# Start-up of the modulation products: one weight block loaded in two halves, the ScalarE square-root table brought in early, filler matmuls removed

A Trainium2 kernel in raw Bass, reviewed for correctness before it was run.

## The reference

~~~python
import jax, jax.numpy as jnp
from jax import lax
import numpy as np
D_MODEL = 1024
BATCH = 1
SEQ = 512
DEPTH = 1
HEAD_DIM = 64
N_HEADS_NSA = 8
N_KV_NSA = 2
GROUP_NSA = N_HEADS_NSA // N_KV_NSA
N_HEADS_DIL = 8
ROPE_THETA = 500000.0
ROPE_DIM = HEAD_DIM // 4
CMP_BLOCK = 32
CMP_STRIDE = 16
CMP_HIDDEN = 256
SLC_BLOCK = 64
SLC_TOPK = 16
WIN_NSA = 512
DIL_CONFIGS = ((128, 1), (512, 4), (2048, 16))
BAND_BLOCK = 128
SLC_CHUNK = 64
N_EXPERTS = 32
TOP_K = 4
D_FF = D_MODEL
SWIGLU_LIMIT = 7.0
SWIGLU_ALPHA = 1.702
RMS_EPS = 1e-6
NEG_INF = -1e30
FORCE_SCORE = 1e9
Q_NSA = N_HEADS_NSA * HEAD_DIM
KV_NSA = N_KV_NSA * HEAD_DIM
Q_DIL = N_HEADS_DIL * HEAD_DIM
MIX_WIDTH = Q_NSA + Q_DIL
IN_WIDTHS = (Q_NSA, KV_NSA, KV_NSA, KV_NSA, KV_NSA, KV_NSA, KV_NSA, 3 * N_HEADS_NSA, Q_DIL, Q_DIL, Q_DIL)
IN_WIDTH = sum(IN_WIDTHS)
IN_SPLITS = tuple(int(s) for s in np.cumsum(IN_WIDTHS)[:-1])
SCALE = HEAD_DIM ** -0.5
kernel_name = "hybrid_nsa_dilated_moe_layer"
def rms_norm(x, g):
    xf = x.astype(jnp.float32)
    y = xf * lax.rsqrt(jnp.mean(xf * xf, axis=-1, keepdims=True) + RMS_EPS)
    return (y * g.astype(jnp.float32)).astype(x.dtype)
def rope_partial(x, positions):
    half = ROPE_DIM // 2
    inv = ROPE_THETA ** (-jnp.arange(half, dtype=jnp.float32) / half)
    ang = positions.astype(jnp.float32)[..., None] * inv
    cos = jnp.cos(ang)[:, :, None, :]
    sin = jnp.sin(ang)[:, :, None, :]
    xr = x[..., :ROPE_DIM].astype(jnp.float32)
    x1, x2 = xr[..., :half], xr[..., half:]
    rot = jnp.concatenate([x1 * cos - x2 * sin, x2 * cos + x1 * sin], axis=-1).astype(x.dtype)
    return jnp.concatenate([rot, x[..., ROPE_DIM:]], axis=-1)
def band_attention(q, k, v, max_dist):
    B, Hk, R, L, hd = q.shape
    blk = BAND_BLOCK
    n_prev = -(-max_dist // blk)
    nb = -(-L // blk)
    pad = nb * blk - L
    qb = jnp.pad(q, ((0, 0), (0, 0), (0, 0), (0, pad), (0, 0))).reshape(B, Hk, R, nb, blk, hd)
    kv_pad = ((0, 0), (0, 0), (n_prev * blk, pad), (0, 0))
    kb = jnp.pad(k, kv_pad).reshape(B, Hk, nb + n_prev, blk, hd)
    vb = jnp.pad(v, kv_pad).reshape(B, Hk, nb + n_prev, blk, hd)
    kseg = jnp.concatenate([kb[:, :, i:i + nb] for i in range(n_prev + 1)], axis=3)
    vseg = jnp.concatenate([vb[:, :, i:i + nb] for i in range(n_prev + 1)], axis=3)
    s = jnp.einsum("bhrnqd,bhnkd->bhrnqk", qb, kseg, preferred_element_type=jnp.float32) * SCALE
    start = jnp.arange(nb)[:, None, None] * blk
    qpos = start + jnp.arange(blk)[None, :, None]
    kpos = start - n_prev * blk + jnp.arange((n_prev + 1) * blk)[None, None, :]
    dist = qpos - kpos
    mask = (dist >= 0) & (dist <= max_dist) & (kpos >= 0)
    s = jnp.where(mask, s, NEG_INF)
    lse = jax.nn.logsumexp(s, axis=-1, keepdims=True)
    p = jnp.exp(s - lse).astype(v.dtype)
    o = jnp.einsum("bhrnqk,bhnkd->bhrnqd", p, vseg).reshape(B, Hk, R, nb * blk, hd)[:, :, :, :L]
    lse = lse.reshape(B, Hk, R, nb * blk)[:, :, :, :L]
    return o, lse
def dilated_attention(q, k, v):
    B, S, H, hd = q.shape
    outs, lses = [], []
    for window, dil in DIL_CONFIGS:
        m = S // dil
        def split(t):
            return t.reshape(B, m, dil, H, hd).transpose(0, 3, 2, 1, 4).reshape(B, H * dil, m, hd)
        o, lse = band_attention(split(q)[:, :, None], split(k), split(v), window // dil)
        outs.append(o[:, :, 0].reshape(B, H, dil, m, hd).transpose(0, 3, 2, 1, 4).reshape(B, S, H, hd))
        lses.append(lse[:, :, 0].reshape(B, H, dil, m).transpose(0, 3, 2, 1).reshape(B, S, H))
    w = jax.nn.softmax(jnp.stack(lses, axis=0), axis=0)
    return jnp.einsum("cbsh,cbshd->bshd", w.astype(q.dtype), jnp.stack(outs, axis=0))
def nsa_attention(q, k_cmp, v_cmp, k_slc, v_slc, k_win, v_win, gates, positions,
                  cmp_pos, w_ck1, w_ck2, w_cv1, w_cv2):
    B, S, Hq, hd = q.shape
    Hk, R = N_KV_NSA, GROUP_NSA
    t = jnp.arange(S)
    def heads_q(a):
        return a.reshape(B, S, Hk, R, hd).transpose(0, 2, 3, 1, 4)
    def heads_kv(a):
        return a.transpose(0, 2, 1, 3)
    n16 = S // CMP_STRIDE
    n_cmp = n16 - 1
    def compress(a, w1, w2):
        seg = heads_kv(a).reshape(B, Hk, n16, CMP_STRIDE, hd)
        blocks = jnp.concatenate([seg[:, :, :-1], seg[:, :, 1:]], axis=3) + cmp_pos
        hid = jax.nn.gelu(blocks.reshape(B, Hk, n_cmp, CMP_BLOCK * hd) @ w1)
        return hid @ w2
    kc = compress(k_cmp, w_ck1, w_ck2)
    vc = compress(v_cmp, w_cv1, w_cv2)
    q_raw = heads_q(q)
    s_c = jnp.einsum("bhrqd,bhcd->bhrqc", q_raw, kc, preferred_element_type=jnp.float32) * SCALE
    c_idx = jnp.arange(n_cmp)
    valid_c = (c_idx[None, :] * CMP_STRIDE + CMP_BLOCK - 1) <= t[:, None]
    p_c = jax.nn.softmax(jnp.where(valid_c, s_c, NEG_INF), axis=-1) * valid_c
    o_cmp = jnp.einsum("bhrqc,bhcd->bhrqd", p_c.astype(vc.dtype), vc)
    n_slc = S // SLC_BLOCK
    j_idx = jnp.arange(n_slc)
    cs = c_idx * CMP_STRIDE
    js = j_idx * SLC_BLOCK
    ov = jnp.clip(jnp.minimum(cs[:, None] + CMP_BLOCK, js[None, :] + SLC_BLOCK)
                  - jnp.maximum(cs[:, None], js[None, :]), 0, None).astype(jnp.float32) / CMP_BLOCK
    p_slc = jnp.einsum("bhqc,cj->bhqj", p_c.sum(axis=2), ov)
    cur = t // SLC_BLOCK
    valid_s = j_idx[None, :] <= cur[:, None]
    forced = (j_idx[None, :] == 0) | (j_idx[None, :] == cur[:, None]) | (j_idx[None, :] == cur[:, None] - 1)
    score = jnp.where(forced, FORCE_SCORE, jnp.where(valid_s, p_slc, -1.0))
    k_sel = min(SLC_TOPK, n_slc)
    _, sel = lax.top_k(score, k_sel)
    q_rot = heads_q(rope_partial(q, positions))
    kb = heads_kv(rope_partial(k_slc, positions)).reshape(B, Hk, n_slc, SLC_BLOCK, hd)
    vb = heads_kv(v_slc).reshape(B, Hk, n_slc, SLC_BLOCK, hd)
    nc = S // SLC_CHUNK
    q_chunks = q_rot.reshape(B, Hk, R, nc, SLC_CHUNK, hd).transpose(3, 0, 1, 2, 4, 5)
    sel_chunks = sel.reshape(B, Hk, nc, SLC_CHUNK, k_sel).transpose(2, 0, 1, 3, 4)
    t_chunks = t.reshape(nc, SLC_CHUNK)
    def one_chunk(args):
        qc, ic, tc = args
        flat = ic.reshape(B, Hk, SLC_CHUNK * k_sel)[..., None, None]
        kg = jnp.take_along_axis(kb, flat, axis=2).reshape(B, Hk, SLC_CHUNK, k_sel * SLC_BLOCK, hd)
        vg = jnp.take_along_axis(vb, flat, axis=2).reshape(B, Hk, SLC_CHUNK, k_sel * SLC_BLOCK, hd)
        kpos = (ic[..., None] * SLC_BLOCK + jnp.arange(SLC_BLOCK)).reshape(B, Hk, SLC_CHUNK, k_sel * SLC_BLOCK)
        s = jnp.einsum("bhrcd,bhckd->bhrck", qc, kg, preferred_element_type=jnp.float32) * SCALE
        mask = (kpos <= tc[:, None])[:, :, None]
        p = jax.nn.softmax(jnp.where(mask, s, NEG_INF), axis=-1)
        return jnp.einsum("bhrck,bhckd->bhrcd", p.astype(vg.dtype), vg)
    o_slc = lax.map(one_chunk, (q_chunks, sel_chunks, t_chunks))
    o_slc = o_slc.transpose(1, 2, 3, 0, 4, 5).reshape(B, Hk, R, S, hd)
    o_win, _ = band_attention(q_rot, heads_kv(rope_partial(k_win, positions)), heads_kv(v_win), WIN_NSA - 1)
    g = jax.nn.sigmoid(gates.reshape(B, S, Hk, R, 3).transpose(0, 2, 3, 1, 4))
    o = g[..., 0:1] * o_cmp + g[..., 1:2] * o_slc + g[..., 2:3] * o_win
    return o.transpose(0, 3, 1, 2, 4).reshape(B, S, Q_NSA)
def mixing(h, positions, w_in, cmp_pos, w_ck1, w_ck2, w_cv1, w_cv2, g_out_nsa, g_out_dil, w_o):
    B, S, _ = h.shape
    proj = h @ w_in
    q_a, kc, vc, ks, vs, kw, vw, gts, q_b, k_b, v_b = jnp.split(proj, IN_SPLITS, axis=-1)
    kvh = lambda a: a.reshape(B, S, N_KV_NSA, HEAD_DIM)
    o_a = nsa_attention(q_a.reshape(B, S, N_HEADS_NSA, HEAD_DIM), kvh(kc), kvh(vc), kvh(ks), kvh(vs),
                        kvh(kw), kvh(vw), gts.reshape(B, S, N_HEADS_NSA, 3), positions,
                        cmp_pos, w_ck1, w_ck2, w_cv1, w_cv2)
    dh = lambda a: a.reshape(B, S, N_HEADS_DIL, HEAD_DIM)
    o_b = dilated_attention(rope_partial(dh(q_b), positions), rope_partial(dh(k_b), positions), dh(v_b))
    o_b = o_b.reshape(B, S, Q_DIL)
    y = jnp.concatenate([rms_norm(o_a, g_out_nsa), rms_norm(o_b, g_out_dil)], axis=-1)
    return y @ w_o
def clamped_swiglu(u):
    x_glu, x_lin = u[..., ::2], u[..., 1::2]
    x_glu = jnp.minimum(x_glu, SWIGLU_LIMIT)
    x_lin = jnp.clip(x_lin, -SWIGLU_LIMIT, SWIGLU_LIMIT)
    return x_glu * jax.nn.sigmoid(SWIGLU_ALPHA * x_glu) * (x_lin + 1)
def moe(h, w_router, b_router, w_up, b_up, w_down, b_down):
    B, S, D = h.shape
    hf = h.reshape(B * S, D)
    logits = (hf @ w_router + b_router).astype(jnp.float32)
    top_val, top_idx = lax.top_k(logits, TOP_K)
    gate = jax.nn.softmax(top_val, axis=-1)
    flat_e = top_idx.reshape(-1)
    order = jnp.argsort(flat_e)
    e_sorted = flat_e[order]
    tok = order // TOP_K
    g_sorted = gate.reshape(-1)[order]
    group_sizes = jnp.zeros((N_EXPERTS,), jnp.int32).at[flat_e].add(1)
    xs = hf[tok]
    up = lax.ragged_dot(xs, w_up, group_sizes) + b_up[e_sorted]
    down = lax.ragged_dot(clamped_swiglu(up), w_down, group_sizes) + b_down[e_sorted]
    out = jnp.zeros_like(hf).at[tok].add(down * g_sorted[:, None].astype(down.dtype))
    return out.reshape(B, S, D)
def setup_inputs(seed: int = 0) -> dict:
    key = jax.random.key(seed)
    ks = jax.random.split(key, 26)
    f32 = jnp.float32
    L = DEPTH
    def nrm(k, shape, scale):
        return jax.random.normal(k, shape, f32) * scale
    def gain(k, shape):
        return 1.0 + 0.05 * jax.random.normal(k, shape, f32)
    start = jax.random.randint(ks[2], (BATCH, 1), 0, 2048, jnp.int32)
    return {
        "x": nrm(ks[0], (BATCH, SEQ, D_MODEL), 1.0),
        "c": nrm(ks[1], (BATCH, D_MODEL), 1.0),
        "positions": start + jnp.arange(SEQ, dtype=jnp.int32)[None, :],
        "w_ada": nrm(ks[3], (L, D_MODEL, 6 * D_MODEL), D_MODEL ** -0.5),
        "b_ada": nrm(ks[4], (L, 6 * D_MODEL), 0.02),
        "g_pre_mix": gain(ks[5], (L, D_MODEL)),
        "g_post_mix": gain(ks[6], (L, D_MODEL)),
        "g_pre_ffn": gain(ks[7], (L, D_MODEL)),
        "g_post_ffn": gain(ks[8], (L, D_MODEL)),
        "w_in": nrm(ks[9], (L, D_MODEL, IN_WIDTH), D_MODEL ** -0.5),
        "cmp_pos": nrm(ks[10], (L, CMP_BLOCK, HEAD_DIM), 0.1),
        "w_cmp_k1": nrm(ks[11], (L, CMP_BLOCK * HEAD_DIM, CMP_HIDDEN), (CMP_BLOCK * HEAD_DIM) ** -0.5),
        "w_cmp_k2": nrm(ks[12], (L, CMP_HIDDEN, HEAD_DIM), CMP_HIDDEN ** -0.5),
        "w_cmp_v1": nrm(ks[13], (L, CMP_BLOCK * HEAD_DIM, CMP_HIDDEN), (CMP_BLOCK * HEAD_DIM) ** -0.5),
        "w_cmp_v2": nrm(ks[14], (L, CMP_HIDDEN, HEAD_DIM), CMP_HIDDEN ** -0.5),
        "g_out_nsa": gain(ks[15], (L, Q_NSA)),
        "g_out_dil": gain(ks[16], (L, Q_DIL)),
        "w_o": nrm(ks[17], (L, MIX_WIDTH, D_MODEL), MIX_WIDTH ** -0.5),
        "w_router": nrm(ks[18], (L, D_MODEL, N_EXPERTS), D_MODEL ** -0.5),
        "b_router": nrm(ks[19], (L, N_EXPERTS), 0.01),
        "w_up": nrm(ks[20], (L, N_EXPERTS, D_MODEL, 2 * D_FF), D_MODEL ** -0.5),
        "b_up": nrm(ks[21], (L, N_EXPERTS, 2 * D_FF), 0.02),
        "w_down": nrm(ks[22], (L, N_EXPERTS, D_FF, D_MODEL), D_FF ** -0.5),
        "b_down": nrm(ks[23], (L, N_EXPERTS, D_MODEL), 0.02),
    }
def reference(x, c, positions, w_ada, b_ada, g_pre_mix, g_post_mix, g_pre_ffn, g_post_ffn,
              w_in, cmp_pos, w_cmp_k1, w_cmp_k2, w_cmp_v1, w_cmp_v2, g_out_nsa, g_out_dil, w_o,
              w_router, b_router, w_up, b_up, w_down, b_down):
    for l in range(DEPTH):
        mod = jax.nn.silu(c) @ w_ada[l] + b_ada[l]
        sh_m, sc_m, gt_m, sh_f, sc_f, gt_f = [m[:, None, :] for m in jnp.split(mod, 6, axis=-1)]
        h = rms_norm(x, g_pre_mix[l]) * (1 + sc_m) + sh_m
        y = mixing(h, positions, w_in[l], cmp_pos[l], w_cmp_k1[l], w_cmp_k2[l], w_cmp_v1[l], w_cmp_v2[l],
                   g_out_nsa[l], g_out_dil[l], w_o[l])
        x = x + gt_m * rms_norm(y, g_post_mix[l])
        h = rms_norm(x, g_pre_ffn[l]) * (1 + sc_f) + sh_f
        y = moe(h, w_router[l], b_router[l], w_up[l], b_up[l], w_down[l], b_down[l])
        x = x + gt_f * rms_norm(y, g_post_ffn[l])
    return x
_drawn_inputs = setup_inputs
def setup_inputs(seed=0):
    import zlib
    import numpy as np
    out = dict(_drawn_inputs(seed))
    spreads = {}
    factors = {'b_up': 6.024, 'b_down': 8.0}
    for name, (base, spread) in spreads.items():
        noise = np.random.default_rng([zlib.crc32(name.encode()), seed]).standard_normal(out[name].shape)
        drawn = base * np.exp(spread * noise) if base else spread * noise
        out[name] = __import__('jax').numpy.asarray(drawn.astype(out[name].dtype))
    for name, factor in factors.items():
        out[name] = (out[name] * factor).astype(out[name].dtype)
    return out
~~~

## The kernel before

This version passed the check below.

Parts that the change does not touch are left out, as marked.

~~~python
from contextlib import ExitStack
import numpy as np
import concourse.bass as bass
from concourse import mybir
ALU = mybir.AluOpType
ACT = mybir.ActivationFunctionType
AX = mybir.AxisListType
F32 = mybir.dt.float32
BF16 = mybir.dt.bfloat16
I32 = mybir.dt.int32
U32 = mybir.dt.uint32
P = 128
SEQ = 512
D = 1024
NT = SEQ // P
KT = D // P
HD = 64
N_EXP = 32
TOP_K = 4
DFF = 1024
EPS = 1e-6
NEG = -1e30
SLOTS = 32
TILE = 4096
LIMIT = 7.0
ALPHA = 1.702
N_SLC, N_WIN, N_DIL = 0, 1, 2
MAGIC = 12582912.0
MAX_CH = 104
N_CYC = 10
N_PART = 4 * N_CYC + 2
C_ID, C_QUART, C_SEL4, C_KEEP = 0, 128, 129, 130
C_TRI, C_LOGM, C_CM, C_CV, C_US, C_INVF = 130, 258, 770, 898, 1026, 1154
C_PCOL, C_TOK, C_KEYC, C_THIRD, C_ORD, C_SPLIT, C_KEYR, C_I96, C_LESS, C_RANK, C_FOLD, C_ALL = 1163, 1164, 1165, 1166, 1167, 1168, 1169, 1201, 1306, 1308, 1340, 1372
def part_of_ranks():
# ... lines 36 to 39 left out
    for x, rank in enumerate(rank_at):
        cycle, n = divmod(x - 1, 3)
        start[rank] = 4 * cycle + (1, 2, 4)[n] if x else 0
        split[rank] = x > 0 and n == 0 and cycle < N_CYC
    return start, split
def rank_of_slots():
# ... lines 46 to 83 left out
def hybrid_layer(nc, a, out):
# ... lines 85 to 93 left out
    tokens = nc.inline_tensor(np.tile(np.arange(SEQ, dtype=np.float32), (SLOTS, 1)), name="token_numbers").ap()
    xn2_d = nc.dram_tensor("xn2_rows", (4 * SEQ, D // 4), F32).ap()
    x2_d = nc.dram_tensor("x2_rows", (SEQ, D), F32).ap()
    acc_d = nc.dram_tensor("token_sums", (SEQ, D), F32).ap()
    bias_d = nc.dram_tensor("bias_parts", (N_EXP, 36, D // 4), BF16).ap()
    halves = acc_d.rearrange("s (h n) -> (s h) n", h=2)
    gbf_d = nc.dram_tensor("gain_row", (P, D), F32).ap()
    mod_d = nc.dram_tensor("mod_rows", (2, D), F32).ap()
    with ExitStack() as ctx:
        W_ALL = 53200
        arena = ctx.enter_context(nc.sbuf_tensor("arena", [P, W_ALL], F32))
        ps = ctx.enter_context(nc.psum_tensor("ps", [P, 8, 512], F32))
        def sem(name):
            return ctx.enter_context(nc.semaphore(name))
# ... lines 108 to 124 left out
        PRE_AT, KEEP_AT = 10 * TILE, 12 * TILE
        stage = [take(0, NT, 512), take(2048, NT, 512)]
        xn = take(0, NT, D)
        cvec, ctmp = take(0, KT), take(KT, 3, KT)
        kdup = take(4096, NT, 6, 2, HD)
        ring = [take(8192, 4096), take(12288, 4096), take(20480, 4096), take(28672, 4096)]
# ... lines 131 to 164 left out
        MOE_AT = cur[0]
# ... lines 166 to 189 left out
        V_AT = cur[0]
# ... lines 191 to 200 left out
        ROUTE_AT = PRE_AT + TILE
        CF_AT = ROUTE_AT - (C_PCOL - C_KEEP)
# ... lines 203 to 211 left out
        R_AT = cur[0]
# ... lines 213 to 235 left out
        before_pos = [take(R_AT + 1024 + 22 * n, N_PART + 2, parts=32, dt=BF16) for n in range(2)]
        n_b = [take(R_AT + 1068 + 64 * n, P, parts=32, dt=BF16) for n in range(2)]
        xgT_words, turned_words = [v.rearrange("p k s -> p (k s)") for v in (xgT, turned)]
        flat_e, over = [xgT_words[:, P * n:P * (n + 1)].rearrange("p (i e) -> p i e", e=32) for n in range(2)]
        off, jump, first_n = [turned_words[:, 32 * n:32 * (n + 1)] for n in range(3)]
        prod = take(R_AT + 1280, 16, 32)
        flatk, chunk_of, slot_of = [take(R_AT + 1792 + 16 * n, 16) for n in range(3)]
        gsum, fold_of = take(R_AT + 1848, NT), take(R_AT + 2112, 16)
        in_slot_tok = xgT_words.bitcast(BF16).rearrange("p (n s) -> p n s", s=SLOTS)
        gate_left = take(R_AT + 2096, 16)
        picked = xg_in[0:32, 0:NT * MAX_CH // 2].bitcast(BF16).rearrange("p (i c) -> p i c", c=MAX_CH)
        FIN_AT = 0 * TILE
        acc_in, gained_y = take(FIN_AT, NT, D), take(FIN_AT + TILE, NT, D)
        result, squared = take(FIN_AT + 2 * TILE, NT, D), take(FIN_AT + 3 * TILE, D)
        x2fin, gbf_fin = take(FIN_AT + 4 * TILE, NT, D), take(FIN_AT + 5 * TILE, D)
        last_slots, last_y = take(FIN_AT + 3 * TILE + D, SEQ), take(FIN_AT + 3 * TILE + D + SEQ, D // 4)
        token_row = take(FIN_AT + 3 * TILE + 2 * D, SEQ, parts=SLOTS)
        last_row = take(FIN_AT + 3 * TILE + 3 * D, 1, parts=SLOTS)
        y_ps = [ps[:, i // 2:8:2, 256 * (i % 2):256 * (i % 2) + 256] for i in range(NT)]
        FIN_ORDER = (0, 2, 3, 1)
        def by_quarter(row):
            return row.rearrange("p (g n) -> p g n", g=4)
        RING = [(("ada", 0), 0), (("ada", 2), 2), (("in", 0), 1), (("ada", 1), 0), (("ada", 3), 2), (("ada", 4), 0),
                (("in", 1), 2), (("ada", 5), 0), (("ada", 6), 1), (("in", 2), 0), (("ada", 7), 1), (("in", 3), 2),
                (("ada", 8), 3), (("in", 4), 1), (("ada", 9), 0), (("ada", 10), 3), (("ada", 11), 0), (("c1", 0), 2),
                (("in", 5), 0), (("wo", 0), 0), (("wo", 1), 1)]
        ADA_AT = {m: n for n, m in enumerate((0, 2, 1, 3, 4, 5, 6, 7, 8, 9, 10, 11))}
        at_ring = {item: n for n, (item, slot) in enumerate(RING)}
        IN_COLS = [(0, 512), (512, 1024), (1024, 1304), (1304, 1816), (1816, 2328), (2328, 2840)]
        def ring_view(n):
            (kind, m), slot = RING[n]
            v = ring[slot]
            if kind == "c1":
                return v.rearrange("p (m n) -> p m n", n=256)
            w = IN_COLS[m][1] - IN_COLS[m][0] if kind == "in" else 512
            return v[:, 0:KT * w].rearrange("p (k n) -> p k n", n=w)
        def before_in_slot(n):
            return [k for k in range(n) if RING[k][1] == RING[n][1]]
        ROWS = [((0, 0), (1, 1)), ((2, 0),), ((3, 0),)]
        units = [(ty, pr, rows) for pr in range(4) for ty in (N_SLC, N_WIN) for rows in ROWS] + \
                [(N_DIL, pr, rows) for pr in range(4, 8) for rows in ROWS]
        def width(u):
            return P * sum(i + 1 for i, _ in units[u][2])
        def span(i, at):
            return slice(P * at, P * (at + i + 1))
        def stat(u, i):
            ty, pr, _ = units[u]
            return 2 * (i + 4 * (pr - 4) + 32 if ty == N_DIL else i + 4 * ty + 8 * pr)
        UNITS, DIL_U = len(units), 24
        def pair_end(pr):
            return 6 * (pr + 1) if pr < 4 else DIL_U + 3 * (pr - 3)
        pair_last = {pair_end(pr) - 1: pr for pr in range(8)}
        consts_in, x_in, vec_in, c_in, pos_in, bias_in, wr_in, wv_in = [
            sem(n) for n in ("consts_in", "x_in", "vec_in", "c_in", "pos_in", "bias_in", "wr_in",
                               "wv_in")]
        ring_in = [sem("ring_in0"), sem("ring_in1"), sem("ring_in2"), sem("ring_in3")]
        ada_ps, gb_sb = [sem(n) for n in ("ada_ps", "gb_sb")]
        row_turn = sem("row_turn")
        mod_copied, mod_out, mod_in = sem("mod_copied"), sem("mod_out"), sem("mod_in")
        bconst, repl_ready, bias_split, bias_out = [sem(n) for n in ("bconst", "repl_ready", "bias_split", "bias_out")]
        vt_ps, vt_sb, row_sb, modc_ps, modc_sb = [sem(n) for n in ("vt_ps", "vt_sb", "row_sb", "modc_ps", "modc_sb")]
        chain = sem("dve_chain")
        silu_e, silu_ready, trig_in, trig_ready = [sem(n) for n in ("silu_e", "silu_ready", "trig_in", "trig_ready")]
        sumsq, ms_ready, root_ready = [sem(n) for n in ("sumsq", "ms_ready", "root_ready")]
        xn_ready, tile_tr, ev_dve, ev_act = [sem(n) for n in ("xn_ready", "tile_tr", "ev_dve", "ev_act")]
        pj_ps, pj_ev, roped, tg_ps, tg_ev, ab_ready = [
            sem(n) for n in ("pj_ps", "pj_ev", "roped", "tg_ps", "tg_ev", "ab_ready")]
        blk_ready, hid_u, gel_in, gel_out, hid_ready, hid_tr, hid_sb, cv_ps, cv_sb = [
            sem(n) for n in ("blk_ready", "hid_u", "gel_in", "gel_out", "hid_ready", "hid_tr",
                             "hid_sb", "cv_ps", "cv_sb")]
        sc_ps, sc_in, sc_exp, pc_ready, pc_tr, pc_sb = [
            sem(n) for n in ("sc_ps", "sc_in", "sc_exp", "pc_ready", "pc_tr", "pc_sb")]
        qk_done, neg_ready, exp_done, scl_ready, scaled_act, scaled_pool = [
            sem(n) for n in ("qk_done", "neg_ready", "exp_done", "scl_ready", "scaled_act", "scaled_pool")]
        tr_done, pt_dve, pv_done, o_ev, o_sq = [
            sem(n) for n in ("tr_done", "pt_dve", "pv_done", "o_ev", "o_sq")]
        sq_added, osum_ps, orstd_ready, y_nsa, y_sum, yg_ready = [
            sem(n) for n in ("sq_added", "osum_ps", "orstd_ready", "y_nsa", "y_sum", "yg_ready")]
        diag_ready, diag_ps, wo_ps, x2_ready, x2_out, xn2_out, logit_ps, mask_ready, count_ps, ctab_ready = [
            sem(n) for n in ("diag_ready", "diag_ps", "wo_ps", "x2_ready", "x2_out", "xn2_out", "logit_ps",
                             "mask_ready", "count_ps", "ctab_ready")]
        gx_in, gx_out = sem("gx_in"), sem("gx_out")
        tile_in = [[sem(f"tile_in{par}{n}") for n in range(6)] for par in range(2)]
        tile_used = [sem(f"tile_used{n}") for n in range(6)]
# ... lines 320 to 322 left out
        SCALED, FIRST_IN, ABOVE, AT_RANK, LATER, TABLES, GATES, PLACES = 1, 2, 3, 4, 5, 6, 7, 8
        FIRST_OUT, RANK, POS, OFF, LISTS = 1, 2, 3, 4, 5
# ... lines 325 to 332 left out
        FILLED = 16
        POOL_GAINS = 2
        BIT_STEPS, SLOT_STEPS = 4, 9
# ... lines 336 to 341 left out
        PJ = {n: NT * n for n in range(6)}
        def pj_bank(t):
            return 4 + t if t < NT else t % 2
        GROUPS = [("qraw", j) for j in range(4)] + [("qrot", j) for j in range(4)] + \
# ... lines 346 to 348 left out
        NORM_X, NORM_O = range(2)
        SQ_X, SQ_ALL = 4, 4 + 3 * NT
# ... lines 351 to 354 left out
        NORM_ALL = 2 + 2 * NT
        ORD, NCH, FIRST = 0, N_PART, 2 * N_PART
        UP_ORDER = [(0, 0), (1, 0), (0, 1), (1, 1), (0, 2), (0, 3), (1, 2), (1, 3)]
        TILE_H, TILE_2 = 0, 8
        BCONST, ONES = 18, 2
        GAIN_BANK = [2, 2, 6, 6]
        TURN_BANK = [4, 5, 6, 7, 0, 1, 0, 1]
        PE_ADA = 4
        block = ctx.enter_context(nc.Block())
        @block.sync
        def _(sp):
# ... lines 366 to 376 left out
            def load_table():
                sp.dma_start(cf, consts[:, C_KEEP:C_ALL]).then_inc(pos_in, 16)
                sp.dma_start(posi[:, :], pos_d.rearrange("a (i p) -> p (a i)", p=P),
                             allow_slow_non_contiguous=True).then_inc(pos_in, 16)
            def load_rows():
                by_place = a["b_ada"][:, 3 * D:5 * D].rearrange("l (z p j) -> p (l z) j", z=2, p=P)
                sp.dma_start(vp[:, 0:2, :], by_place, allow_slow_non_contiguous=True).then_inc(wr_in, 16)
                sp.dma_start(vp[:, 2, :], a["g_pre_ffn"].rearrange("l (p j) -> p (l j)", p=P),
                             allow_slow_non_contiguous=True).then_inc(wr_in, 16)
                sp.dma_start(brow[:, :], a["b_router"].broadcast_to([P, 32])).then_inc(wr_in, 16)
            def slot_used(n):
                kind, m = RING[n][0]
                done, count = {"ada": (ada_ps if m < PE_ADA else row_sb, ADA_AT.get(m, 0) + 1), "in": (pj_ps, NT * (m + 1)), "c1": (hid_u, 1),
                               "wo": (wo_ps, 2 * (2 * NT - 1 + m))}[kind]
                sp.wait_ge(done, count)
            for n, ((kind, m), slot) in enumerate(RING):
                if before_in_slot(n):
                    slot_used(before_in_slot(n)[-1])
                if kind == "ada":
                    src = w_ada[:, :, m * 512:(m + 1) * 512]
                elif kind == "in":
                    src = w_in[:, :, IN_COLS[m][0]:IN_COLS[m][1]]
                elif kind == "c1":
                    src = w_c1[0]
                else:
                    src = w_o[:, :, m * 512:(m + 1) * 512]
                sp.dma_start(ring_view(n), src).then_inc(ring_in[slot], 16)
                if (kind, m) == ("ada", 3):
                    load_table()
                if (kind, m) == ("in", 1):
                    load_rows()
                    for dup in range(2):
                        sp.dma_start(w2k[:, :, dup, :], a["w_cmp_k2"][0].rearrange("(j p) d -> p j d", p=P))\
                          .then_inc(wr_in, 16)
                    sp.dma_start(w2v[:, :, :], a["w_cmp_v2"][0].rearrange("(j p) d -> p j d", p=P)).then_inc(wr_in, 16)
                    sp.dma_start(wr[:, :, :], a["w_router"][0].rearrange("(p k) e -> p k e", p=P)).then_inc(wr_in, 16)
                if (kind, m) == ("in", 5):
                    sp.wait_ge(gb_sb, 2)
                    sp.dma_start(gbf_d, gbf).then_inc(gbf_out, 16)
                if (kind, m) == ("ada", 11):
                    sp.wait_ge(bias_out, 96)
                    sp.wait_ge(row_sb, ADA_AT[10] + 1)
                    sp.dma_start(wv_half[0], w_c1[1][:, 0:8, :]).then_inc(wv_in, 16)
                if (kind, m) == ("ada", 10):
                    sp.wait_ge(tg_ps, at_group[("dup", 5)] + 1)
                    sp.dma_start(wv_half[1], w_c1[1][:, 8:16, :]).then_inc(wv_in, 16)
            def load_tile(n, par, e):
                part = w_up[n] if n < 4 else w_dn[n - 4]
                src = part[:, bass.ds(e, 1)] if not isinstance(e, int) else part[:, e:e + 1]
                sp.dma_start(take((6 * (1 - par) + n) * TILE, TILE), src.rearrange("p e n -> p (e n)"))\
                  .then_inc(tile_in[par][n], 16)
            def load_bias(b4, e):
                src = bias_d[bass.ds(e, 1)] if not isinstance(e, int) else bias_d[e:e + 1]
                sp.dma_start(biasw[0:36, b4, :], src.rearrange("e r n -> (e r) n")).then_inc(biasw_in[b4], 16)
            sp.wait_ge(bconst, BCONST)
            fill = halves.rearrange("(r p) n -> p r n", p=P)
# ... lines 433 to 439 left out
            for i in range(NT):
# ... lines 441 to 454 left out
                if i == NT - 2:
                    slot_used(at_ring[("wo", 0)])
                    load_tile(2, 1, 1)
                    slot_used(at_ring[("wo", 1)])
                    load_tile(3, 1, 1)
            def of_place(table, q, lo, hi):
# ... lines 461 to 477 left out
            load_tile(5, 0, 0)
            def load_expert(q, done, par, slot):
                e = of_place(ORD, q, 0, N_EXP - 1)
                used = of_place(FIRST, done, 1, MAX_CH)
                if par:
                    load_bias(slot, e)
                for n in (0, 1):
                    sp.wait_ge(tile_used[n], used)
# ... lines 486 to 490 left out
                for n in (4, 5):
                    sp.wait_ge(tile_used[n], used)
                    if not par and n == 4:
                        load_bias(slot, e)
                    load_tile(n, par, e)
            with sp.Fori(0, N_CYC) as cyc:
# ... lines 497 to 514 left out
        def _(pool):
            pool.wait_ge(ring_in[0], 32)
            pool.dma_start(bias_f[:, 0:512], a["b_up"][0].rearrange("e (h n) -> (e h) n", h=4)).then_inc(bias_in, 16)
            pool.dma_start(bias_f[:, 512:768], a["b_down"][0].rearrange("e (h n) -> (e h) n", h=4)).then_inc(bias_in, 16)
# ... lines 519 to 629 left out
                pool.wait_ge(gathered, c * 16 + 48)
                pool.sem_inc(turn, 1)
                pool.tensor_copy(idxg, gidx_all[:, bass.ds(c + 3, 1)]).then_inc(idx_moved, 1)
                pool.wait_ge(idx_moved, c + 1)
                pool.wait_ge(xg_turned, c + 3)
                pool.sem_inc(turn, 1)
                gather(idxg)
                add_rows(c)
            pool.wait_ge(x2_back, 16)
            for i in range(POOL_GAINS):
                pool.wait_ge(row_sums, i + 1)
                pool.tensor_tensor(gained_y[:, i, :], acc_in[:, i, :], gbf_fin, ALU.mult).then_inc(gain_ready, 1)
        @block.scalar
        def _(act_e):
            def root(norm):
                act_e.wait_ge(ms_ready, norm + 1)
                act_e.activation(st[:, 2, :], st[:, 1, :], ACT.Sqrt).then_inc(root_ready, 1)
                if norm == NORM_O:
                    act_e.wait_ge(orstd_ready, 1)
            junk = pbuf[:, 3, :]
            def square(src, col, before):
                act_e.activation(junk, src, ACT.Square, accum_out=st[:, 0, col:col + 1]).then_inc(sumsq, 1)
                act_e.wait_ge(sumsq, before + 1)
            act_e.wait_ge(c_in, 16)
            act_e.activation(ctmp[:, 0, :], cvec, ACT.Exp, scale=-1.0).then_inc(silu_e, 1)
            act_e.wait_ge(silu_ready, 1)
            act_e.wait_ge(x_in, 16 * NT)
            for i in range(NT):
                act_e.activation(xn[:, i, :], xs[:, i, :], ACT.Square, accum_out=st[:, 0, i:i + 1])\
                    .then_inc(sumsq, 1)
            root(NORM_X)
            for half in range(2):
                act_e.wait_ge(ab_ready, half + 1)
                for kt in (4 * half + 1, 4 * half + 3):
                    act_e.wait_ge(tile_tr, TILE_H + kt + 1)
                    act_e.activation(hT[:, kt, :], ps[:, TURN_BANK[kt], :], ACT.Identity, bias=ab1[:, 8 + kt:9 + kt],
                                     scale=ab1[:, kt:kt + 1]).then_inc(ev_act, 1)
            def proj_evac(n):
                for i in range(NT):
                    t = PJ[n] + i
                    b = ps[:, pj_bank(t), :]
                    if n == 3 and i >= 2:
                        mod_part(6 + i)
                    if n == 4:
                        gelu(i)
                    act_e.wait_ge(pj_ps, t + 1)
                    if n == 0 or n == 3 or n == 4:
                        if i == 0 and n == 3:
                            act_e.wait_ge(tg_ps, at_group[("qrot", 3)] + 1)
                        if i == 0 and n == 4:
                            act_e.wait_ge(tg_ps, at_group[("kwin", 1)] + 1)
                        act_e.activation(stage[1 if n == 4 else 0][:, i, :], b, ACT.Copy).then_inc(pj_ev, 1)
                    elif n == 1:
# ... lines 683 to 764 left out
            def root_of(k, col):
                act_e.wait_ge(ms_ready, k)
                act_e.activation(st[:, 2, col:col + 1], st[:, 1, col:col + 1], ACT.Sqrt).then_inc(root_ready, 1)
            for i in range(NT):
                for n in range(2):
                    t = 2 * i + n
                    half = yrow[i % 2][:, 512 * n:512 * (n + 1)]
                    act_e.wait_ge(wo_ps, 2 * t + 1)
                    if i >= 2 and n == 0:
                        act_e.wait_ge(xn2_out, 16 * (i - 1))
                    act_e.activation(half, ps[:, t % 2 * 2, :], ACT.Copy, scale=orstd[:, i:i + 1]).then_inc(y_nsa, 1)
# ... lines 776 to 806 left out
            with act_e.Fori(0, total - 1) as c:
# ... lines 808 to 815 left out
                sigmoids(c + 1)
            act_e.activation(fin[:, 16:17], gk[:, 0, 0:1], ACT.Sqrt)
            for i in range(NT):
                act_e.wait_ge(row_sums, i + 1)
                act_e.activation(squared, acc_in[:, i, :], ACT.Square, accum_out=fin[:, i:i + 1]).then_inc(sumsq, 1)
                act_e.wait_ge(sumsq, SQ_ALL + i + 1)
            act_e.wait_ge(ms_ready, NORM_ALL + 1)
            act_e.activation(fin[:, 8:12], fin[:, 0:4], ACT.Sqrt, scale=1.0 / D, bias=fin[:, 19:20])
            act_e.activation(fin[:, 4:8], fin[:, 0:4], ACT.Identity, scale=1.0 / D, bias=fin[:, 19:20])\
                .then_inc(root_ready, 1)
        @block.vector
        def _(v):
# ... lines 828 to 857 left out
            v.wait_ge(silu_e, 1)
            link(v.tensor_scalar(ctmp[:, 1, :], ctmp[:, 0, :], 1.0, None, ALU.add))
            link(v.reciprocal(ctmp[:, 2, :], ctmp[:, 1, :]))
            link(v.tensor_tensor(c_act, cvec, ctmp[:, 2, :], ALU.mult))
            v.tensor_copy(silu_c, bc(c_act, 2, 32)).then_inc(silu_ready, 1)
            v.wait_ge(vt_ps, 1)
            link(v.tensor_copy(vt, ps[:, 7, 0:88]))
            v.tensor_copy(posT, ps[:, 7, 128:144]).then_inc(vt_sb, 1)
            def ada_rows(n):
# ... lines 867 to 870 left out
                if n < PE_ADA:
                    v.wait_ge(ada_ps, at + 1)
                    v.tensor_copy(row, ps[:, 2, :]).then_inc(row_sb, 1)
                    return
                at = at_ring[("ada", n)]
                v.wait_ge(ring_in[RING[at][1]], 16 * (len(before_in_slot(at)) + 1))
                w = ring_view(at)
                link(v.tensor_scalar(row, w[:, 0, :], c_act[:, 0:1], None, ALU.mult))
                for j in range(1, KT):
# ... lines 880 to 926 left out
            def rope(view, n, heads_n):
                x1, x2 = view[:, :, :, 0:8], view[:, :, :, 8:16]
                cos, sin = bc(trig[:, 1], 2, heads_n), bc(trig[:, 0], 2, heads_n)
                tb = [rope_t[:, m, 0:NT * heads_n * 8].rearrange("p (i h d) -> p i h d", i=NT, h=heads_n)
                      for m in range(4)]
                for dst, src, w in ((0, x1, cos), (1, x2, sin), (2, x2, cos), (3, x1, sin)):
                    ins = v.tensor_tensor(tb[dst], src, w, ALU.mult)
                link(ins)
                v.tensor_tensor(x1, tb[0], tb[1], ALU.subtract)
                v.tensor_tensor(x2, tb[2], tb[3], ALU.add).then_inc(roped, 1)
                v.wait_ge(roped, n)
            def group_evac(g):
                kind, j = GROUPS[g]
                v.wait_ge(tg_ps, g + 1)
                b = ps[:, 4 + g % 4, :]
                if kind in ("qraw", "qrot", "qdil"):
                    dst = {"qraw": qraw, "qrot": qrot, "qdil": qdil}[kind][:, j, :]
                    v.tensor_scalar(dst, b, HD ** -0.5, None, ALU.mult).then_inc(tg_ev, 1)
                elif kind == "dup" and j < 4:
                    if j == 0:
                        v.wait_ge(bias_out, 96)
                    v.tensor_copy(kc[0:HD, j, :], b[0:HD, :])
                    v.tensor_copy(kc[HD:P, j, 0:SEQ - 1], b[HD:P, 1:SEQ]).then_inc(tg_ev, 1)
                else:
                    dst = kslc[:, j - 4, :] if kind == "dup" else kwin[:, j, :] if kind == "kwin" else kdil[:, j, :]
                    v.tensor_copy(dst, b).then_inc(tg_ev, 1)
            def heads_of(buf):
# ... lines 954 to 988 left out
            for q in range(4):
                src = bass.AP(kc.tensor, kc.offset + q * SEQ, [[kc.ap[0][0], P], [2, 16], [16, 31]])
                ins = v.tensor_tensor(blk[:, :, q, 0:31], src, bc(posT, 2, 31), ALU.add)
            ins.then_inc(blk_ready, 1)
            v.wait_ge(pj_ev, PJ[3] + NT)
# ... lines 994 to 1023 left out
            for g in range(2):
                src = bc(hps[:, :, 64 + 32 * g:96 + 32 * g], 2, 4)
                ins = v.tensor_copy(hidv[:, :, g], src)
            ins.then_inc(hid_sb, 1)
            v.wait_ge(cv_ps, 1)
# ... lines 1029 to 1135 left out
            def route(i):
# ... lines 1137 to 1147 left out
                link(v.tensor_tensor(mine, bc(const(C_I96, 32), 1, TOP_K), bc(eidx[:, i, :], 2, 32), ALU.is_equal))
                with nc.allow_low_precision("sums of zeros and ones are exact"):
                    v.tensor_reduce(maskb[:, i, :], mine.rearrange("p k e -> p e k"), AX.X, ALU.add)\
                        .then_inc(mask_ready, 1)
# ... lines 1152 to 1264 left out
            BASE = links[0]
            PER = 5
# ... lines 1267 to 1321 left out
            tstep(v.tensor_tensor(half, r, r, ALU.mult))
            tstep(v.tensor_tensor(half, half, ms, ALU.mult))
            tstep(v.tensor_scalar(half, half, -0.5, 1.5, ALU.mult, ALU.add))
            tstep(v.tensor_tensor(r, r, half, ALU.mult))
            for i in FIN_ORDER:
                if i < POOL_GAINS:
                    v.wait_ge(gain_ready, i + 1)
                v.wait_ge(x2_in[i], 16)
                v.scalar_tensor_tensor(out=result[:, i, :], in0=gained_y[:, i, :], scalar=r[:, i:i + 1],
                                       in1=x2fin[:, i, :], op0=ALU.mult, op1=ALU.add).then_inc(fin_dve, 1)
        @block.tensor
        def _(pe):
            pe.wait_ge(consts_in, 16)
            pe.wait_ge(vec_in, 16 * 8)
            pe.transpose(ps[:, 7, 0:88], vr, ident[0:88, 0:88])
            pe.transpose(ps[:, 7, 128:144], cposr, ident[0:16, 0:16]).then_inc(vt_ps, 1)
            def idle_products(n):
                for _ in range(n):
                    pe.matmul(ps[:, 0, 0:P], ident, ident, start=True, stop=True)
            idle_products(9)
            pe.wait_ge(silu_ready, 1)
            def arrived(item):
                n = at_ring[item]
                pe.wait_ge(ring_in[RING[n][1]], 16 * (len(before_in_slot(n)) + 1))
                return ring_view(n)
            def ada(n):
                w = arrived(("ada", n))
                if n:
                    pe.wait_ge(row_sb, ADA_AT[n])
                for j in range(KT):
                    g = j % 4
                    ins = pe.matmul(ps[32 * g:32 * g + 32, 2, :], silu_c[:, j, :], w[:, j, :],
                                    start=(j < 4), stop=(j >= 4))
                ins.then_inc(ada_ps, 1)
            def ada_t(n):
                row = mrow[:, ADA_AT[n] % 2, :]
                pe.wait_ge(row_sb, ADA_AT[n] + 1)
                total = ck[:, C_SEL4:C_SEL4 + 1] if n < PE_ADA else ones_f[:, 0:1]
                if 6 <= n < 10:
                    if n > 6:
                        pe.wait_ge(mod_copied, n - 6)
                    ins = pe.matmul(ps[0:1, 2, :], total, row, start=True, stop=True)
                else:
                    for q in range(4):
                        ins = pe.matmul(ps[:, 3, 4 * n + q:4 * n + q + 1], row[:, q * P:(q + 1) * P],
                                        total, start=True, stop=True)
                ins.then_inc(modc_ps, 1)
            def turn_tiles(part):
                for kt in part:
                    if kt >= 6:
                        pe.wait_ge((ev_dve, ev_act)[kt % 2], 3)
                    for i in range(NT):
                        if kt == 0:
                            pe.wait_ge(xn_ready, i + 1)
                        ins = pe.transpose(ps[:, TURN_BANK[kt], i * P:(i + 1) * P], xn[:, i, kt * P:(kt + 1) * P], ident)
                    ins.then_inc(tile_tr, 1)
            pe.wait_ge(vt_sb, 1)
            ada(0)
            turn_tiles(range(4))
            idle_products(6)
            ada(2)
            ada_t(0)
            ada_t(2)
            idle_products(2)
            turn_tiles((4, 5))
            def first_projection():
                w = arrived(("in", 0))
                for i in range(NT):
                    for kt in range(4):
                        if i == 0:
                            pe.wait_ge((ev_dve, ev_act)[kt % 2], kt // 2 + 1)
                        pe.matmul(ps[:, pj_bank(i), :], hT[:, kt, i * P:(i + 1) * P], w[:, kt, :],
                                  start=(kt == 0), stop=False)
                        if i == 3 and kt == 1:
                            ada_t(3)
                    if i == 1:
                        ada(1)
                    if i == 2:
                        ada_t(1)
                        ada(3)
                for kt in (4, 5):
                    pe.wait_ge((ev_dve, ev_act)[kt % 2], 3)
                    for i in range(NT):
                        pe.matmul(ps[:, pj_bank(i), :], hT[:, kt, i * P:(i + 1) * P], w[:, kt, :],
                                  start=False, stop=False)
                    if kt == 4:
# ... lines 1408 to 1415 left out
            def project(n, between):
                w = arrived(("in", n))
                width = IN_COLS[n][1] - IN_COLS[n][0]
                for i in range(NT):
# ... lines 1420 to 1428 left out
            def turn_group(g):
                kind, j = GROUPS[g]
                if g >= 4:
                    pe.wait_ge(tg_ev, g - 3)
                for i in range(NT):
                    if kind == "dup":
                        src = kdup[:, i, j].rearrange("p u d -> p (u d)")
                    else:
                        buf = stage[{"qraw": 0, "qrot": 0, "kwin": 1, "qdil": 0, "kdil": 1}[kind]]
                        src = buf[:, i, j * P:(j + 1) * P]
                    ins = pe.transpose(ps[:, 4 + g % 4, i * P:(i + 1) * P], src, ident)
                ins.then_inc(tg_ps, 1)
            def turn_groups(lo, hi):
# ... lines 1442 to 1449 left out
            def hidden():
                gain_product(0, (mod_copied, 4))
                wk = arrived(("c1", 0))
                pe.wait_ge(wv_in, 32)
                pe.wait_ge(blk_ready, 1)
# ... lines 1455 to 1510 left out
            def qk(u):
# ... lines 1512 to 1522 left out
                for i, at in rows:
                    for h in range(2):
                        dims = slice(HD * h, HD * h + HD)
                        q = (qdil[dims, pr - 4] if ty == N_DIL else qrot[dims, pr])[:, i * P:(i + 1) * P]
                        k = (kdil[dims, pr - 4] if ty == N_DIL else (kslc, kwin)[ty][dims, pr // 2])[:, 0:P * (i + 1)]
                        ins = pe.matmul(ps[:, b + h, span(i, at)], q, k, start=(ty == N_DIL and at == 0),
                                        stop=(i == rows[-1][0]),
                                        skip_group_check=True)
# ... lines 1531 to 1563 left out
            def pv(u):
                ty, pr, rows = units[u]
                bank = 6 + pr % 2
                copied(u)
                if (u == 0 or u - 1 in pair_last) and pr >= 2:
                    pe.wait_ge(o_ev, pr - 1)
                    pe.wait_ge(o_sq, pr - 1)
                if ty == N_WIN and rows[0][0] == 0:
                    pe.wait_ge(pc_sb, 2)
                    both = slice(64 * (pr % 2), 64 * (pr % 2) + 64)
# ... lines 1574 to 1576 left out
                for i, at in rows:
                    for kb in range(i + 1):
                        for h in range(2):
                            hd = 2 * pr + h
                            val = v_dil[:, kb, (hd - 8) * HD:(hd - 7) * HD] if ty == N_DIL else \
                                (v_slc, v_win)[ty][:, kb, pr // 2 * HD:(pr // 2 + 1) * HD]
                            first = kb == 0 and (ty == N_DIL or ty == N_SLC and i == 0)
                            ins = pe.matmul(ps[64 * h:64 * h + 64, bank, i * P:(i + 1) * P], val,
                                            pT[:, u % 2, h, span(0, at + kb)], start=first,
                                            stop=(ty != N_SLC and kb == i), skip_group_check=True)
                ins.then_inc(pv_done, 1)
            qk(2)
# ... lines 1589 to 1634 left out
            pe.wait_ge(o_ev, 8)
            wo = [arrived(("wo", n)) for n in range(2)]
            for i in range(NT):
                for n in range(2):
                    t = 2 * i + n
                    for grp in range(2):
# ... lines 1641 to 1646 left out
                        ins.then_inc(wo_ps, 1)
                        if t == 0 and grp == 0:
                            square_sums()
                    if i:
# ... lines 1651 to 1704 left out
            def gate_products(m):
                pe.wait_ge(gate_ready, m + 1)
                for n in range(16):
                    ins = pe.matmul(ps[0:32, 6, 0:MAX_CH], in_slot_gate[m][:, n, :], in_chunk[:, n, :],
                                    start=(m == 0 and n == 0), stop=(m == 2 and n == 15))
                return ins
            gate_products(0)
# ... lines 1712 to 1721 left out
            pe.wait_ge(ctab_ready, 1)
            def part(q, par, slot, loads, bias_loads, with_third):
                def of_part(table, lo, hi):
                    at = ctab[0:1, q + table:q + table + 1] if isinstance(q, int) else ctab[0:1, bass.ds(q + table, 1)]
# ... lines 1726 to 1728 left out
                with pe.Fori(0, chunks) as j:
# ... lines 1730 to 1733 left out
                    for y, n in UP_ORDER:
                        if y == 0:
                            pe.wait_ge(tile_in[par][3 if n == 2 and with_third else n], loads)
                        for k in range(2):
                            for g in range(4):
                                at = y * D + 256 * g
                                ins = pe.matmul(out_of(y, g), xgT[:, 2 * n + k, :],
                                                tiles[par][n][:, k, at:at + 256],
                                                start=(n == 0 and k == 0), stop=False)
                        if y:
                            ins.then_inc(tile_used[n], 1)
                        if n == 3:
                            pe.wait_ge(biasw_in[slot], bias_loads)
                            for g in range(4):
                                ins = pe.matmul(out_of(y, g), bsel[:, y, g, :], biasw[:, slot, :],
                                                start=False, stop=True)
                            ins.then_inc(up_ps[y], 1)
                    pe.wait_ge(y_ready, c + 1)
                    for g in range(4):
                        pe.matmul(out_of(5, g), bsel[:, 2, g, :], biasw[:, slot, :], start=True, stop=False)
                    for y in range(2):
                        pe.wait_ge(actT_ready[y], c + 1)
                        pe.wait_ge(tile_in[par][4 + y], loads)
                        for k in range(4):
                            for g in range(4):
                                ins = pe.matmul(out_of(5, g), actT[:, y, k, :],
                                                tiles[par][4 + y][:, k, 256 * g:256 * (g + 1)],
                                                start=False, stop=(y == 1 and k == 3))
                        ins.then_inc(tile_used[4 + y], 1)
            part(0, 1, 2, 16, 16, False)
# ... lines 1764 to 1780 left out
_INS = ["x", "c", "positions", "w_ada", "b_ada", "g_pre_mix", "g_post_mix", "g_pre_ffn", "g_post_ffn", "w_in",
        "cmp_pos", "w_cmp_k1", "w_cmp_k2", "w_cmp_v1", "w_cmp_v2", "g_out_nsa", "g_out_dil", "w_o", "w_router",
        "b_router", "w_up", "b_up", "w_down", "b_down"]
def kernel(**inputs):
# ... lines 1785 to 1788 left out
    for name in _INS:
        arr = np.ascontiguousarray(inputs[name])
        arrays[f"in_{name}"] = arr
        args[name] = nc.dram_tensor(f"in_{name}", arr.shape, mybir.dt.from_np(arr.dtype), kind="ExternalInput").ap()
    out = nc.dram_tensor("out_y", (SEQ, D), F32, kind="ExternalOutput").ap()
# ... lines 1794 to 1797 left out
~~~

## The change

The change shortens the stretch before the first projection. The `w_ada` block `("ada", 2)` arrives as two DMAs, with a new semaphore `half_in` for the first half, so TensorE can start its first four products while the other half is still in flight. ScalarE runs a one-column `Sqrt` while it would otherwise wait for `x`, so the switch to the square-root table is off the critical path of the first norm. Six filler matmuls that bridged the old wait are dropped, and the `row_turn` semaphore gives way to the new one.

~~~diff
--- before.py
+++ after.py
@@ -258,8 +258,9 @@
         RING = [(("ada", 0), 0), (("ada", 2), 2), (("in", 0), 1), (("ada", 1), 0), (("ada", 3), 2), (("ada", 4), 0),
                 (("in", 1), 2), (("ada", 5), 0), (("ada", 6), 1), (("in", 2), 0), (("ada", 7), 1), (("in", 3), 2),
                 (("ada", 8), 3), (("in", 4), 1), (("ada", 9), 0), (("ada", 10), 3), (("ada", 11), 0), (("c1", 0), 2),
                 (("in", 5), 0), (("wo", 0), 0), (("wo", 1), 1)]
+        HALVED = ("ada", 2)
         ADA_AT = {m: n for n, m in enumerate((0, 2, 1, 3, 4, 5, 6, 7, 8, 9, 10, 11))}
         at_ring = {item: n for n, (item, slot) in enumerate(RING)}
         IN_COLS = [(0, 512), (512, 1024), (1024, 1304), (1304, 1816), (1816, 2328), (2328, 2840)]
         def ring_view(n):
@@ -289,9 +290,9 @@
             sem(n) for n in ("consts_in", "x_in", "vec_in", "c_in", "pos_in", "bias_in", "wr_in",
                                "wv_in")]
         ring_in = [sem("ring_in0"), sem("ring_in1"), sem("ring_in2"), sem("ring_in3")]
         ada_ps, gb_sb = [sem(n) for n in ("ada_ps", "gb_sb")]
-        row_turn = sem("row_turn")
+        half_in = sem("half_in")
         mod_copied, mod_out, mod_in = sem("mod_copied"), sem("mod_out"), sem("mod_in")
         bconst, repl_ready, bias_split, bias_out = [sem(n) for n in ("bconst", "repl_ready", "bias_split", "bias_out")]
         vt_ps, vt_sb, row_sb, modc_ps, modc_sb = [sem(n) for n in ("vt_ps", "vt_sb", "row_sb", "modc_ps", "modc_sb")]
         chain = sem("dve_chain")
@@ -399,9 +400,13 @@
                 elif kind == "c1":
                     src = w_c1[0]
                 else:
                     src = w_o[:, :, m * 512:(m + 1) * 512]
-                sp.dma_start(ring_view(n), src).then_inc(ring_in[slot], 16)
+                if (kind, m) == HALVED:
+                    sp.dma_start(ring_view(n)[:, 0:4, :], src[:, 0:4, :]).then_inc(half_in, 16)
+                    sp.dma_start(ring_view(n)[:, 4:8, :], src[:, 4:8, :]).then_inc(ring_in[slot], 16)
+                else:
+                    sp.dma_start(ring_view(n), src).then_inc(ring_in[slot], 16)
                 if (kind, m) == ("ada", 3):
                     load_table()
                 if (kind, m) == ("in", 1):
                     load_rows()
@@ -652,8 +657,9 @@
                 act_e.wait_ge(sumsq, before + 1)
             act_e.wait_ge(c_in, 16)
             act_e.activation(ctmp[:, 0, :], cvec, ACT.Exp, scale=-1.0).then_inc(silu_e, 1)
             act_e.wait_ge(silu_ready, 1)
+            act_e.activation(ctmp[:, 0, 0:1], ctmp[:, 0, 0:1], ACT.Sqrt)
             act_e.wait_ge(x_in, 16 * NT)
             for i in range(NT):
                 act_e.activation(xn[:, i, :], xs[:, i, :], ACT.Square, accum_out=st[:, 0, i:i + 1])\
                     .then_inc(sumsq, 1)
@@ -1344,13 +1350,19 @@
                 n = at_ring[item]
                 pe.wait_ge(ring_in[RING[n][1]], 16 * (len(before_in_slot(n)) + 1))
                 return ring_view(n)
             def ada(n):
-                w = arrived(("ada", n))
                 if n:
                     pe.wait_ge(row_sb, ADA_AT[n])
+                if ("ada", n) == HALVED:
+                    pe.wait_ge(half_in, 16)
+                    w = ring_view(at_ring[HALVED])
+                else:
+                    w = arrived(("ada", n))
                 for j in range(KT):
                     g = j % 4
+                    if j == 4 and ("ada", n) == HALVED:
+                        arrived(HALVED)
                     ins = pe.matmul(ps[32 * g:32 * g + 32, 2, :], silu_c[:, j, :], w[:, j, :],
                                     start=(j < 4), stop=(j >= 4))
                 ins.then_inc(ada_ps, 1)
             def ada_t(n):
@@ -1377,9 +1389,8 @@
                     ins.then_inc(tile_tr, 1)
             pe.wait_ge(vt_sb, 1)
             ada(0)
             turn_tiles(range(4))
-            idle_products(6)
             ada(2)
             ada_t(0)
             ada_t(2)
             idle_products(2)
~~~

## The check

The check is the build for the chip, then a run in the instruction-level simulator with its race detector on. The run must end, and the outputs must be finite and agree with the reference within bounds. The ways it can end:

A. it passes
B. a data race: two accesses to the same memory (SBUF, PSUM or DRAM) that nothing orders, a PSUM bank conflict among them
C. a semaphore race: a wait that different increments can meet, or an increment or clear that is not ordered with a wait and can change what the wait sees
D. deadlock or hang: instructions wait on each other for ever, whether the build finds the cycle, the simulator stops, or the run times out
E. NaN or inf turns up in an output or on the way
F. wrong values: finite, but they differ from the reference by more than the check allows
G. a read of memory that was never written or still holds another tile's data, or an access out of bounds
H. the build refuses the kernel: no space, an operand or instruction that the hardware rules do not allow, or a check of the builder such as low-precision accumulation
I. the chip stops the program with an error

## The review, before the run

**Halved load.** Slot 2 is used first by `("ada", 2)`, so no earlier ring item has to be drained.
- The first DMA fills `ring_view(n)[:, 0:4, :]` and adds 16 to `half_in`. The second fills `[:, 4:8, :]` and adds 16 to `ring_in[2]`. The halves are disjoint and match the source slices.
- TensorE waits `half_in` at 16 before j = 0, and `arrived(HALVED)` waits `ring_in[2]` at 16·(0+1) before j = 4. Each product reads only a half that has been waited for.
- `half_in` has one producer and one wait. `ring_in[2]` still gains exactly 16 per ring item, so all later counts on slot 2 hold.
- The next load into slot 2, `("ada", 3)`, waits `ada_ps` at ADA_AT[2]+1 = 2. That comes after the last product of `ada(2)`, hence after both halves were written and read. No semaphore race is visible.

**Order of waits in `ada`.** `row_sb` is now waited for before the data. For n = 2 it needs 1, which VectorE gives after copying `ada(0)` out of bank 2. Neither wait depends on the other, so no cycle appears.

**Filler matmuls.** `idle_products(6)` wrote only bank 0 columns 0:128 and signalled nothing. `idle_products(2)` and the bank 0 transpose of kt = 4 remain in TensorE order. Safe.

**Semaphore `row_turn`.** No visible line uses it. A use in an omitted line would be a name error at build, which is unlikely.

**The new Sqrt, inputs.** `act_e.activation(ctmp[:, 0, 0:1], ctmp[:, 0, 0:1], ACT.Sqrt)` reads exp(-c), which is positive and finite. It follows `wait_ge(silu_ready, 1)`. VectorE's reads of `ctmp[:, 0, :]` are linked before that increment, so the read of Exp's result and the overwrite are both ordered against earlier work.

**The new Sqrt, output.** This place deserves the least trust.
- `cvec, ctmp = take(0, KT), take(KT, 3, KT)` puts `ctmp[:, 0, 0:1]` at arena word 8.
- `xn = take(0, NT, D)` covers words 0 to 4095, so `xn[:, 0, :]` holds words 0 to 1023 and includes word 8.
- The next ScalarE instruction that writes is `act_e.activation(xn[:, i, :], xs[:, i, :], ACT.Square, ...)` with i = 0. Two ScalarE writes therefore hit the same word.
- Between them stands only `act_e.wait_ge(x_in, 16 * NT)`. That counts DMAs of `x` and says nothing about completion of the Sqrt, which carries no `then_inc`.
- Before the change, Exp's write into this region was ordered with the Square by the round trip `silu_e` → VectorE → `silu_ready`. The new write comes after that round trip and has no successor to it.

Does queue order on one engine count as ordering? The kernel's own habits say it does not.
- `square` reuses `junk` and follows each activation with `act_e.wait_ge(sumsq, before + 1)`.
- The final loop reuses `squared` and also waits on `sumsq` every trip.
- The first norm loop writes four distinct rows `xn[:, i, :]` and has no waits.
- The late table load writes its own scratch column, `fin[:, 16:17]`.

These waits make sense if same-engine overwrites must be ordered by a semaphore. The values would probably come out right in FIFO order, since the Square result is only scratch and VectorE fills `xn` later. A race detector would still see an unordered write after write. A `then_inc` and wait after the Sqrt would close it.

**Numerics.** The same eight products go into bank 2 in the same order, with the same start and stop flags.

Chances: A 0.20, B 0.72, C 0.02, D 0.01, E 0.01, F 0.01, G 0.01, H 0.02, I 0.00.

Forecast: B

## The result

The version failed with a data race.

~~~text
RaceCondition: Single-core race (core 0)
WRITE(arena) without proper synchronization with prior op WRITE(arena) which is Activation instruction #2, but this WRITE is only synchronized with Activation instructions through #1.
Prior Instruction I-692 : ACT Activation wait:S[silu_ready]>=1 out=[dt.float32@arena_set+8:[[53200, 128], [1, 1]]] in=[dt.float32@arena_set+8:[[53200, 128], [1, 1]], 0, 1, 0] func=ActivationFunctionType.Sqrt 
Current Instruction I-694 : ACT Activation wait:S[x_in]>=64 out=[dt.float32@arena_set:[[53200, 128], [1, 1024]], dt.float32@arena_set+43064:[[53200, 128], [1, 1]]] in=[dt.float32@arena_set+36864:[[53200, 128], [1, 1024]], 0, 1, 0] func=ActivationFunctionType.Square  update:S[sumsq]++1
~~~

## The repair

A later version passed the same check. Against the failing version:

~~~diff
--- before.py
+++ after.py
@@ -652,19 +652,20 @@
                 if norm == NORM_O:
                     act_e.wait_ge(orstd_ready, 1)
             junk = pbuf[:, 3, :]
             def square(src, col, before):
                 act_e.activation(junk, src, ACT.Square, accum_out=st[:, 0, col:col + 1]).then_inc(sumsq, 1)
                 act_e.wait_ge(sumsq, before + 1)
             act_e.wait_ge(c_in, 16)
             act_e.activation(ctmp[:, 0, :], cvec, ACT.Exp, scale=-1.0).then_inc(silu_e, 1)
             act_e.wait_ge(silu_ready, 1)
-            act_e.activation(ctmp[:, 0, 0:1], ctmp[:, 0, 0:1], ACT.Sqrt)
+            act_e.wait_ge(consts_in, 16)
+            act_e.activation(fin[:, 16:17], ident[:, 0:1], ACT.Sqrt)
             act_e.wait_ge(x_in, 16 * NT)
             for i in range(NT):
                 act_e.activation(xn[:, i, :], xs[:, i, :], ACT.Square, accum_out=st[:, 0, i:i + 1])\
                     .then_inc(sumsq, 1)
             root(NORM_X)
             for half in range(2):
                 act_e.wait_ge(ab_ready, half + 1)
                 for kt in (4 * half + 1, 4 * half + 3):
                     act_e.wait_ge(tile_tr, TILE_H + kt + 1)
~~~

## Why

The fault is one added line and the place where it writes: `act_e.activation(ctmp[:, 0, 0:1], ctmp[:, 0, 0:1], ACT.Sqrt)`.

**The overlap.** `cvec, ctmp = take(0, KT), take(KT, 3, KT)` starts `ctmp` at word KT = 8 of the arena. `xn = take(0, NT, D)` starts at word 0, so `xn[:, 0, :]` is words 0 to 1023 and contains word 8. The tool message gives the same addresses. The Sqrt writes `arena_set+8:[[53200, 128], [1, 1]]`. The Square writes `arena_set:[[53200, 128], [1, 1024]]`. The Square's accumulator output at `arena_set+43064` plays no part.

**The order of events on ScalarE.**
- Exp runs first and carries `.then_inc(silu_e, 1)`. VectorE waits for it with `v.wait_ge(silu_e, 1)` and in the end raises `silu_ready`. ScalarE waits for that, so Exp is known to be complete. This is the message's "synchronized with Activation instructions through #1".
- The Sqrt comes next, as Activation instruction #2. It has no `then_inc`, and no later ScalarE instruction raises a semaphore that is waited for before the Square, so its completion is not known there.
- ScalarE then executes `act_e.wait_ge(x_in, 16 * NT)`, printed as `S[x_in]>=64`. Going by its name and count, that semaphore counts the four loads of `x`. The detector takes no completion of the Sqrt from it.
- The first Square (i = 0, since its output starts at word 0) writes over word 8. The detector finds two writes to one word with only program order between them and stops.

The version before the change passed because Exp was the only earlier ScalarE writer in that region, and the round trip through `silu_e` and `silu_ready` covered it. The new instruction comes after that round trip, and no later one covers it before the Square.

**The repair.** The line that removes the race is `act_e.activation(fin[:, 16:17], ident[:, 0:1], ACT.Sqrt)`. Its output is no longer inside `xn`, so the Square and the Sqrt share no word. This is a cure, because the conflicting write no longer exists; no order was added between the two instructions. The result is not meant to be used, and the kernel's later table load already writes the same column with `act_e.activation(fin[:, 16:17], gk[:, 0, 0:1], ACT.Sqrt)`.

The input moved as well; `ctmp` itself lies under `xn`. `act_e.wait_ge(consts_in, 16)` belongs to that new input. TensorE waits for the same semaphore at the same value before it uses `ident`. The wait does not order the Sqrt against the Square.

The repair leaves the halved load, `half_in`, the reordered waits in `ada` and the removal of `idle_products(6)` as they were, and that version passed. They have nothing to do with the failure.

**Not settled.** No run shows whether moving the output alone, with the input still `ctmp[:, 0, 0:1]`, would pass. The Square would then overwrite a word that an uncounted ScalarE instruction reads. A `then_inc` on the original Sqrt with a ScalarE wait before the first Square should also give the missing order; not run.

## On a chip

Probably no harm: the Trainium skill's page on PSUM says that ScalarE's queue is strict FIFO, and the Square's elementwise output appears to be scratch that is replaced before TensorE reads `xn` behind `xn_ready`; the lines that would replace it are left out of the print. No measurement of two successive ScalarE writes to one word is shown, so harmlessness is inferred and not run.

## The review in hindsight

The forecast was right, and for the cause that the tool then reported. The deciding step was to work out addresses instead of trusting names: "`cvec, ctmp = take(0, KT), take(KT, 3, KT)` puts `ctmp[:, 0, 0:1]` at arena word 8", and "`xn[:, 0, :]` holds words 0 to 1023 and includes word 8".

The second step was to ask what the wait between the two writes counts. The review answered that `x_in` "says nothing about completion of the Sqrt, which carries no `then_inc`".

It raised one open question, whether queue order on one engine counts as ordering. It answered that from the kernel's own waits after `junk` and `squared`, and the run agreed. It also pointed to the late table load's own column `fin[:, 16:17]`, which is where the repair moved the output.

## What to carry to other kernels

When a dummy instruction is added only for a side effect such as a table load, treat its output as a real write. Compute its arena address and look for every buffer that aliases it, above all the next one the same engine writes. This race detector did not accept program order on ScalarE between two writes to one word: its message counted Activation instructions through #1, the one whose completion ScalarE had waited for by way of `silu_e` and `silu_ready`. Check for each earlier write which semaphore, waited for before the next write, reports its completion. Give such an instruction a scratch word of its own, and a wait for whatever new input it reads.
